# A change to a kernel

A Trainium2 kernel in raw Bass. Each change is traced through the code before it is run; then its result is given, and at the end why.

## The inputs

From the reference program:

~~~python
D_MODEL = 1024
BATCH = 1
SEQ = 1024
DEPTH = 1
DEC_BATCH = 8
DEC_SEQ = 8
PAST_LEN = 8192
PAGE_SIZE = 128
W_LRU = D_MODEL
LRU_BLOCKS = 8
LRU_BW = W_LRU // LRU_BLOCKS
CONV_W = 4
RG_C = 8.0
GLA_HEADS = 4
GLA_DK = (D_MODEL // 2) // GLA_HEADS
GLA_DV = D_MODEL // GLA_HEADS
GATE_RANK = 16
GATE_NORM = 16.0
CHUNK = 64
IN_SIZES = [W_LRU, W_LRU, GLA_HEADS * GLA_DK, GLA_HEADS * GLA_DK,
            GLA_HEADS * GLA_DV, GLA_HEADS * GLA_DV, GATE_RANK, 2 * D_MODEL]
N_IN = sum(IN_SIZES)
IN_SPLITS = [int(s) for s in np.cumsum(IN_SIZES)[:-1]]
EPS = 1e-6
kernel_name = "hawk_gla_parallel_gated_step"
_drawn_inputs = setup_inputs
def setup_inputs(seed: int = 0) -> dict:
    key = jax.random.key(seed)
    ks = jax.random.split(key, 24)
    nrm = lambda k_, shape, s: jax.random.normal(k_, shape, jnp.float32) * s
    u = jax.random.uniform(ks[9], (DEPTH, W_LRU), jnp.float32, 0.9, 0.999)
    s = u ** (1.0 / RG_C)
    lam = jnp.log(s) - jnp.log1p(-s)
    return {
        "x_prompt": nrm(ks[0], (BATCH, SEQ, D_MODEL), 1.0),
        "x_sample": nrm(ks[1], (DEC_BATCH, DEC_SEQ, D_MODEL), 1.0),
        "state_lru_h": nrm(ks[2], (DEPTH, DEC_BATCH, W_LRU), 0.5),
        "state_lru_conv": nrm(ks[3], (DEPTH, DEC_BATCH, CONV_W - 1, W_LRU), 1.0),
        "state_gla": nrm(ks[4], (DEPTH, DEC_BATCH, GLA_HEADS, GLA_DK, GLA_DV), 0.5),
        "norm_g": 1.0 + nrm(ks[5], (DEPTH, D_MODEL), 0.01),
        "w_in": nrm(ks[6], (DEPTH, D_MODEL, N_IN), D_MODEL ** -0.5),
        "conv_w": nrm(ks[7], (DEPTH, CONV_W, W_LRU), CONV_W ** -0.5),
        "conv_b": nrm(ks[8], (DEPTH, W_LRU), 0.01),
        "w_r": nrm(ks[10], (DEPTH, LRU_BLOCKS, LRU_BW, LRU_BW), LRU_BW ** -0.5),
        "b_r": nrm(ks[11], (DEPTH, W_LRU), 0.01),
        "w_i": nrm(ks[12], (DEPTH, LRU_BLOCKS, LRU_BW, LRU_BW), LRU_BW ** -0.5),
        "b_i": nrm(ks[13], (DEPTH, W_LRU), 0.01),
        "lam": lam,
        "w_a2": nrm(ks[14], (DEPTH, GATE_RANK, GLA_HEADS * GLA_DK), GATE_RANK ** -0.5),
        "b_a": nrm(ks[15], (DEPTH, GLA_HEADS * GLA_DK), 0.01),
        "gla_norm_g": 1.0 + nrm(ks[16], (DEPTH, GLA_HEADS * GLA_DV), 0.01),
        "w_lru_o": nrm(ks[17], (DEPTH, W_LRU, D_MODEL), W_LRU ** -0.5),
        "w_gla_o": nrm(ks[18], (DEPTH, GLA_HEADS * GLA_DV, D_MODEL), (GLA_HEADS * GLA_DV) ** -0.5),
        "b_merge": nrm(ks[19], (DEPTH, 2 * D_MODEL), 0.01),
        "w_out": nrm(ks[20], (DEPTH, D_MODEL, D_MODEL), D_MODEL ** -0.5),
        "final_norm_g": 1.0 + nrm(ks[21], (D_MODEL,), 0.01),
    }
def setup_inputs(seed=0):
    import zlib
    import numpy as np
    out = dict(_drawn_inputs(seed))
    spreads = {}
    factors = {'norm_g': 3.746,
     'b_r': 38.698,
     'b_i': 26.418,
     'b_a': 24.294,
     'gla_norm_g': 46.607,
     'b_merge': 28.717,
     'final_norm_g': 30.141,
     'conv_b': 3.263}
    for name, (base, spread) in spreads.items():
        noise = np.random.default_rng([zlib.crc32(name.encode()), seed]).standard_normal(out[name].shape)
        drawn = base * np.exp(spread * noise) if base else spread * noise
        out[name] = __import__('jax').numpy.asarray(drawn.astype(out[name].dtype))
    for name, factor in factors.items():
        out[name] = (out[name] * factor).astype(out[name].dtype)
    return out
~~~

## The kernel

This version passes the check below. Parts that the changes do not touch are left out, as marked.

~~~python
import concourse.bass as bass
from concourse import mybir
from contextlib import ExitStack
F32 = mybir.dt.float32
F32R = mybir.dt.float32r
BF16 = mybir.dt.bfloat16
U32 = mybir.dt.uint32
U16 = mybir.dt.uint16
ALU = mybir.AluOpType
ACT = mybir.ActivationFunctionType
P = 128
D = 1024
KT = D // P
SEQ = 1024
NSEQ, SLEN = 8, 8
STOK = NSEQ * SLEN
NTOK = SEQ + STOK
PIECE = 364
PIECES = 3
TOK = PIECE * PIECES
CONV = 4
HIST = CONV - 1
# ... lines 23 to 28 left out
NCHUNK = SEQ // CHUNK
TTILES = NCHUNK + 1
# ... lines 31 to 36 left out
COL_X, COL_Z, COL_Q, COL_K, COL_V, COL_ZG = 0, D, 2 * D, 2 * D + 512, 3 * D, 4 * D
COL_A = 5 * D
COL_GA = COL_A + RANK
COL_GB = COL_GA + D
N_IN = COL_GB + D
R_CONVW, R_CONVB, R_BR, R_BI, R_LAM, R_GN, R_BM, R_BA = 0, 4, 5, 6, 7, 8, 9, 11
R_H0, R_CS = 12, 20
NROW = R_CS + NSEQ * HIST
# ... lines 45 to 66 left out
def build(nc, t, out):
    ctx = ExitStack()
    with ctx:
        base = -(-nc.sbuf_base // 32) * 32
        def at(name, shape, dt, offset):
            return nc.alloc_sbuf_tensor_at(name, shape, dt, offset=base + offset)
        TILE = TOK * 4
# ... lines 74 to 80 left out
        xn = at("xn", [P, 2, KT, TOK], F32R, o_xn)
        raw = at("raw", [P, 2, KT, P], F32, o_raw)
        whi = at("whi", [P, 2, KT, P], F32R, o_hi)
        wlo = at("wlo", [P, 2, KT, P], F32R, o_lo)
        keep = at("keep", [P, KT, TOK], F32, o_keep)
        a = [o_const]
        def take(name, shape, dt, size):
            h = at(name, shape, dt, a[0])
            a[0] += -(-size // 32) * 32
            return h
        ident = take("ident", [P, P], F32, P * 4)
        vec = take("vec", [P, KT, NROW], F32, KT * NROW * 4)
# ... lines 93 to 95 left out
        rstd = take("rstd", [P, 32], F32, 128)
        o_glaconst = a[0]
        ones = take("ones", [P, P], F32, P * 4)
        notfirst = take("notfirst", [P, TOK], BF16, TOK * 2)
# ... lines 100 to 105 left out
        alo = take("alo", [3 * A2, TOK], F32R, TILE)
        tails = at("tails", [P, KT, NTAIL], F32, o_alo)
        o_last = o_alo + -(-(PIECES - 1) * PIECE * 4 // 32) * 32
        aw = at("aw", [P, KT, A2], F32R, o_last)
        araw = at("araw", [P, KT, RANK], F32, o_alo + KT * NTAIL * 4)
        assert KT * NTAIL * 4 + KT * RANK * 4 <= o_last - o_alo and o_last + KT * A2 * 4 <= o_alo + TILE
        o_work = a[0]
        w = [o_work]
        def work(name, shape, dt, size):
            h = at(name, shape, dt, w[0])
# ... lines 116 to 118 left out
        xc = work("xc", [P, TOK], F32, TILE)
        late = at("late", [P, 2, TOK], F32, w[0])
        xcs = work("xcs", [P, 2, TOK], F32R, 2 * TILE)
        tr = work("tr", [P, TOK], F32, TILE)
        ti = work("ti", [P, TOK], F32, TILE)
        dec = work("dec", [P, TOK], F32, TILE)
        wt = work("wt", [P, TOK], F32, TILE)
        tz = work("tz", [P, TOK], F32, TILE)
        sz = work("sz", [P, TOK], F32, TILE)
        hh = work("hh", [P, TOK], F32, TILE)
        fix = work("fix", [P, NSEQ], F32, NSEQ * 4)
        graw = work("graw", [P, 2, P], F32, 2 * P * 4)
        ghi = work("ghi", [P, 2, P], F32R, 2 * P * 4)
        glo = work("glo", [P, 2, P], F32R, 2 * P * 4)
        xt = at("xt", [P, TTILES, D], F32, o_work)
# ... lines 134 to 139 stand in the diff
        qb = work("qb", [P, TOK], F32, TILE)
        kb = work("kb", [P, TOK], F32, TILE)
        gb = work("gb", [P, TOK], F32, TILE)
        skey = at("skey", [P, P], F32R, w[0])
        svhi = at("svhi", [P, DV], F32R, w[0] + P * 4)
        svlo = at("svlo", [P, DV], F32R, w[0] + (P + DV) * 4)
        dd = work("dd", [P, TOK], F32, TILE)
        qk = work("qk", [P, 2, TOK], F32, 2 * TILE)
        qks = work("qks", [P, len(SLEVELS), STOK], F32, len(SLEVELS) * STOK * 4)
        vT = work("vT", [P, TOK], F32, TILE)
        vv = work("vv", [P, TTILES, DV], F32, TTILES * DV * 4)
        att = work("att", [P, TTILES, P], F32, TTILES * P * 4)
        skeys = at("skeys", [P, NSEQ, P], F32R, w[0])
        kt = work("kt", [P, TOK], F32, TILE)
        kT = work("kT", [P, TTILES, P], F32, TTILES * P * 4)
# ... lines 155 to 157 left out
        assert w[0] <= nc.sbuf_usable_end - base and o_work + 2 * KT * TILE <= nc.sbuf_usable_end - base
        assert NTAIL * KT * 4 <= TILE
        oo = [gb, kb]
        inv = qk[:, 1, :]
        ring = [dd, kt]
        wos = at("wos", [P, 2, KT, D], F32R, o_xn)
        woraw = at("woraw", [P, D], F32, o_xn + 2 * KT * D * 4)
        mal = at("mal", [P, 2, NTOK], F32, o_glaconst)
        assert o_glaconst + 2 * NTOK * 4 <= o_work
        w[0] = o_work
        ms = (whi, wlo)
        xr = work("xr", [P, 2, D], F32, 2 * D * 4)
        yy = work("yy", [P, 2, D], F32, 2 * D * 4)
        fng = work("fng", [P, D], F32, D * 4)
        junk1 = work("junk1", [P, D], F32, D * 4)
        ylo = work("ylo", [STOK, D], F32, D * 4)
# ... lines 174 to 179 stand in the diff
            return ps[:, b + j, 0:columns(j).stop - columns(j).start]
        def slot3(b):
            return ps[:, b:b + PIECES, 0:PIECE]
        def p3(ap):
            return ap.rearrange("p (a b) -> p a b", a=PIECES)
        scratch = nc.dram_tensor("branch_a", (KT, P, TOK), F32, kind="Internal").ap()
# ... lines 186 to 192 stand in the diff
            "r_done", "i_done", "r_tanh", "i_tanh", "a_ok", "t_ok", "i_x", "a_sq", "w_ok", "m_ok", "u_ok",
            "fix_step", "h_ok", "hz_ok", "h_tail", "tails_T", "tails_ok", "tails_out",
            "act_hi", "act_lo", "ga_done", "ma_ok", "ma_out",
            "dve_passed", "pe_passed", "sp_passed", "act_passed",
            "alo_in", "alo_hi", "alo_lo", "alo_mm", "alo_first", "alo_ok", "wa2_in", "wa2_hi", "wa2_lo", "att_zero", "c_full", "c_act", "c_dve",
            "g_abs", "g_exp", "g_ln", "g_ok", "b_ok", "q_ok", "k_ok", "lev_d", "lev_e", "lev_qk", "vT_ok",
            "kt_d", "kt_e", "kt_ok", "qb_e", "qb_ok", "dlast_ok", "st_ok", "ktm_ok", "att_step", "st0_in", "st_out", "st0_out",
            "smp_hi", "smp_lo", "smask_ok", "o_sq", "sq_sum", "n_rstd", "zg_tanh", "zg_silu", "o_norm", "og0_ok", "og1_ok",
            "gb_tanh0", "gb_tanh1", "wo_in", "wo_hi", "wo_lo", "mal_in0", "mal_in1", "yb_part", "merged0", "merged1",
            "fng_in", "m_hi", "m_lo", "y_mm", "y_res", "y_sq", "y_rms", "y_rstd", "y_ok", "y_out0", "y_out1",
            "ylo_ok", "ylo_add", "yh_mm", "yh_res", "yh_sq", "yh_sum", "yh_rms",
        )}
        s_x = [sem(f"x_in{n}") for n in range(4)]
        s_raw = [sem(f"raw_in{n}") for n in range(2)]
        s_xr = [sem(f"xr_in{n}") for n in range(2)]
# ... lines 208 to 229 left out
        w_in = t["w_in"][0].rearrange("(k p) n -> p k n", p=P)
# ... lines 231 to 239 left out
        SAMPLE, LAST = 1, TTILES - 1
        def store_y(sp, n):
            dst, r0, nr = y_rows[ORDER[n]]
            if n == LAST:
                for e in range(2):
                    sp.wait_ge(s["y_ok"], n + 1 + e)
                    sp.dma_start(dst[r0:r0 + nr, e * 512:(e + 1) * 512], yy[0:nr, n % 2, e * 512:(e + 1) * 512]).then_inc(y_out[n % 2], 16)
                return
            sp.wait_ge(s["y_ok"], n + 1)
            sp.dma_start(dst[r0:r0 + nr, :], yy[0:nr, n % 2, :]).then_inc(y_out[n % 2], 16)
        block = ctx.enter_context(nc.Block())
        @block.sync
        def _(sp):
            def load_x(n):
                src, r0, nr = x_rows[n]
# ... lines 255 to 263 stand in the diff
            row(R_CONVW, t["conv_w"][0])
            for r, name in ((R_CONVB, "conv_b"), (R_BR, "b_r"), (R_BI, "b_i"), (R_LAM, "lam"), (R_GN, "gla_norm_g"), (R_BA, "b_a")):
                row(r, t[name])
            row(R_BM, t["b_merge"].rearrange("o (r d) -> (o r) d", r=2))
            row(R_H0, t["state_lru_h"][0])
# ... lines 269 to 275 stand in the diff
            def load(n, slot, src):
                sp.wait_ge(s["lo_ok"], n - 1)
                sp.sem_inc(s["sp_passed"], 1)
                sp.dma_start(raw[:, slot], src).then_inc(s_raw[slot], 16)
            def load_gates(i):
                sp.dma_start(graw[:, 0], t["w_r"][0][i]).then_inc(s["g_in"], 16)
                sp.dma_start(graw[:, 1], t["w_i"][0][i]).then_inc(s["g_in"], 16)
            sp.wait_ge(s["x_T"], TTILES)
            load_gates(0)
            sp.dma_start(araw[:, :, :], w_in[:, :, COL_A:COL_A + RANK]).then_inc(s["alo_in"], 16)
            with sp.Fori(1, KT) as i:
                load(2 * i, 0, w_in[:, :, bass.ds(i * P + COL_X, P)])
                load(2 * i + 1, 1, w_in[:, :, bass.ds(i * P + COL_Z, P)])
                sp.wait_ge(s["g_lo"], i)
                load_gates(i)
            for i in range(2):
                load(N_MIXA + i, i, w_in[:, :, COL_GA + i * P:COL_GA + (i + 1) * P])
            with sp.Fori(0, KT - 2) as i:
                load(2 * i + N_MIXA + 2, 0, w_in[:, :, bass.ds(i * P + (COL_GA + 2 * P), P)])
# ... lines 295 to 297 left out
            with sp.Fori(0, HEADS) as h:
                for j, (col, step) in enumerate(((COL_Q, P), (COL_K, P), (COL_V, DV), (COL_V + P, DV), (COL_ZG, DV), (COL_ZG + P, DV))):
                    load(6 * h + (N_GLA + j), (N_GLA + j) % 2, w_in[:, :, bass.ds(h * step + col, P)])
# ... lines 301 to 305 left out
            with sp.Fori(0, KT // 2) as i:
                for j in range(2):
                    load(2 * i + (N_GB + j), (N_GB + j) % 2, w_in[:, :, bass.ds(i * 2 * P + (COL_GB + j * P), P)])
            sp.wait_ge(s["ma_out"], 16 * KT)
            with sp.Fori(0, KT // 2) as i:
                for j in range(2):
# ... lines 312 to 316 left out
                    sp.dma_start(mal[:, j, :], scratch[2 * i + j][:, 0:NTOK]).then_inc(mal_in[j], 16)
            sp.wait_ge(s["job_done"], N_YB + KT)
            sp.dma_start(fng[:, :], t["final_norm_g"].rearrange("(o d) -> o d", o=1).to_broadcast([P, D])).then_inc(s["fng_in"], 16)
            for n in range(TTILES):
# ... lines 321 to 326 left out
            store_y(sp, TTILES - 1)
# ... lines 328 to 331 left out
        def _(pool):
            n = [0]
            def step(ins):
                n[0] += 1
                ins.then_inc(s["pool_step"], 1)
                pool.wait_ge(s["pool_step"], n[0])
            for name in STARTS_AT_ONE:
                pool.sem_inc(s[name], 1)
            step(pool.memset(ident[:, :], 0.0))
            pool.affine_select(out=ident[:, :], in_=ident[:, :], compare_op=ALU.not_equal, fill=1.0, base=0,
                               pattern=[[-1, P]], channel_multiplier=1).then_inc(s["ident_ok"], 1)
            def lo(i, c):
                pool.wait_ge(s["hi_ok"], 2 * i + (c + 1))
                pool.tensor_tensor(wlo[:, c % 2], raw[:, c % 2], whi[:, c % 2].bitcast(F32), ALU.subtract).then_inc(s["lo_ok"], 1)
# ... lines 346 to 368 left out
            step(pool.memset(notfirst[:, SEQ:NTOK].rearrange("p (n c) -> p n c", c=SLEN)[:, :, 0:1], 0.0))
            pool.memset(notfirst[:, NTOK:TOK], 0.0).then_inc(s["masks_ok"], 1)
            lo(1, 1)
            with pool.Fori(2, (N_YB + KT) // 2) as i:
                lo(i, 0)
                lo(i, 1)
        @block.tensor
        def _(pe):
            def split_product(dst, wh, wl, mh, ml, first, last):
                pe.matmul(dst, wh, mh, start=first, stop=False)
                pe.matmul(dst, wh, ml, start=False, stop=False)
                return pe.matmul(dst, wl, mh, start=False, stop=last)
            def piece(c, b, mov, j, ks=range(KT)):
                for k in ks:
                    cols = columns(j)
# ... lines 384 to 389 stand in the diff
                    ins = piece(c, b, mov, j)
                ins.then_inc(s["job_done"], 1)
            def x_transpose(n):
                nr = x_rows[n][2]
                pair = ps[:, bankX[n % 2], :]
                pe.wait_ge(s["x_scaled"], n + 1)
                if n >= 2:
                    pe.wait_ge(s["x_lo"], n - 1)
                for k in range(KT):
                    ins = pe.transpose(pair[:, k // 4, (k % 4) * P:(k % 4) * P + nr], xt[0:nr, n, k * P:(k + 1) * P],
                                       ident[0:nr, 0:nr])
                ins.then_inc(s["x_T"], 1)
# ... lines 402 to 432 stand in the diff
            pe.wait_ge(s["pad_ok"], 2)
            pe.wait_ge(s["vec_ok"], 1)
            piece(0, bankA, xn, 2).then_inc(s["job_done"], 1)
            piece(1, bankB, xn, 2).then_inc(s["job_done"], 1)
            def gate_pair(i, evacuated, gates):
                pe.wait_ge(s["xc_lo"], i + 1)
                pe.wait_ge(s["g_lo"], i + 1)
                for g in gates:
                    b = (bankA, bankB)[g]
                    if g == 0:
                        pe.wait_ge(s["x_evac"], evacuated)
                        pe.wait_ge(s["r_tanh"], i + ONE)
                    else:
                        pe.wait_ge(s["z_silu"], i + (ONE + 1))
                    for j in range(PIECES):
                        cols = columns(j)
                        ins = split_product(part_of(b, j), ghi[:, g, :], glo[:, g, :], xcs[:, 0, cols], xcs[:, 1, cols],
                                            True, True)
                    ins.then_inc(s["r_done"] if g == 0 else s["i_done"], 1)
            with pe.Fori(0, KT - 1) as i:
                pe.wait_ge(s["x_evac"], i + 1)
                pe.wait_ge(s["r_tanh"], i + ONE)
                job(i, N_LRU + 2, bankA, xn)
                gate_pair(i, i + 2, (1, 0))
                pe.wait_ge(s["i_tanh"], i + (ONE + 1))
                job(i, N_LRU + 3, bankB, xn)
            gate_pair(KT - 1, KT, (0, 1))
            pe.wait_ge(s["r_tanh"], KT + ONE)
            job(0, N_MIXA, bankA, xn)
            pe.wait_ge(s["i_tanh"], KT + ONE)
            job(0, N_MIXA + 1, bankB, xn)
            pe.wait_ge(s["ga_done"], 1)
            job(0, N_MIXA + 2, bankA, xn)
            pe.wait_ge(s["ga_done"], 2)
            with pe.Fori(0, KT - 3) as i:
                pe.wait_ge(s["ma_ok"], i + ONE)
                pe.wait_ge(s["lo_ok"], 2 * i + (N_MIXA + 4))
                for k in range(KT):
                    pe.wait_ge(s["act_lo"], k + 1)
                    piece(N_MIXA + 3, bankB, act_s, 0, range(k, k + 1))
                piece(N_MIXA + 3, bankB, act_s, 1)
                piece(N_MIXA + 3, bankB, act_s, 2).then_inc(s["job_done"], 1)
                pe.wait_ge(s["ga_done"], i + 3)
                job(i, N_MIXA + 4, bankA, xn)
# ... lines 477 to 483 left out
            for k in range(KT):
                ins = pe.transpose(ps[0:NTAIL, 6 + k // 4, (k % 4) * P:(k % 4 + 1) * P], tails[:, k, :], ident[:, :])
# ... lines 486 to 488 left out
            for j in range(PIECES):
                for k in range(KT):
                    for r in range(2):
                        ins = pe.matmul(ps[0:2 * RANK, bankA + j, 0:PIECE], aw[:, k, :], xn[:, r, k, j * PIECE:(j + 1) * PIECE],
                                        start=(k == 0 and r == 0), stop=(k == KT - 1 and r == 1))
                ins.then_inc(s["alo_mm"], 1)
            pe.wait_ge(s["masks_ok"], 1)
            pe.wait_ge(s["alo_ok"], 2)
            pe.wait_ge(s["lo_ok"], N_GLA + 1)
            piece(N_GLA, bankA, xn, 0)
            piece(N_GLA, bankA, xn, 1)
            pe.wait_ge(s["alo_ok"], PIECES)
            piece(N_GLA, bankA, xn, 2).then_inc(s["job_done"], 1)
            pe.wait_ge(s["tails_ok"], 2)
            pe.wait_ge(s["ma_ok"], KT + ONE)
            with pe.Fori(0, HEADS) as h:
# ... lines 505 to 507 left out
                def gate(j):
                    def emit(b):
                        return pe.matmul(ps[:, b, 0:PIECE], wa2[:, :], alo[:, j * PIECE:(j + 1) * PIECE], start=True, stop=True)
                    c_step(f"g{j}", emit)
                def diagonal(n):
                    def emit(b):
                        for c in range(4):
                            cols = slice((4 * n + c) * P, (4 * n + c + 1) * P)
                            ins = pe.matmul(ps[:, b, c * P:(c + 1) * P], kb[:, cols], qb[:, cols], start=True, stop=True)
# ... lines 517 to 526 left out
                def turn(n):
                    def emit(b):
                        for i in range(2):
                            ins = pe.transpose(ps[:, b, i * P:(i + 1) * P], att[:, 4 * n + 2 * i + 1, :], ident[:, :])
                        return ins
                    c_step(f"att{n}", emit)
                def sample_levels(b):
                    for l, m in enumerate(SLEVELS):
                        pe.matmul(ps[0:STOK, b, 32 * l:32 * l + 32], qks[:, l, :], half(qks[:, l, :], m, 1), start=True, stop=True)
                    return pe.matmul(ps[0:STOK, b, 128:128 + STOK], kb[:, SEQ:NTOK], qb[:, SEQ:NTOK], start=True, stop=True)
                def transposes(prefix, src, groups):
                    for name in groups:
                        g = "abc".index(name)
                        def emit(b):
                            if g == 2:
                                pe.sem_inc(s["pe_passed"], 1)
                            for n in range(4 * g, min(4 * g + 4, TTILES)):
                                nr = P if n < NCHUNK else STOK
                                ins = pe.transpose(ps[0:nr, b, (n % 4) * P:(n % 4 + 1) * P], src[:, n * P:n * P + nr], ident[:, :])
# ... lines 546 to 563 left out
                def part(c, b, j, ks=range(KT)):
                    ins = piece(N_GLA + c, b, xn, j, ks)
# ... lines 566 to 589 left out
                def mean_square(j):
                    def emit(b):
                        return pe.matmul(ps[:, b, 0:PIECE], ones[:, :], qk[:, 0, j * PIECE:(j + 1) * PIECE], start=True, stop=True)
                    c_step(f"nrm{j}", emit)
                def start_job(c):
                    pe.wait_ge(s["lo_ok"], 6 * h + (N_GLA + c + 1))
# ... lines 596 to 682 left out
            job(0, N_GB + 1, bankB, xn)
            with pe.Fori(1, KT // 2) as i:
                for j, b in ((0, bankA), (1, bankB)):
                    pe.wait_ge(gb_tanh[j], i + ONE)
                    job(i, N_GB + j, b, xn)
# ... lines 688 to 695 left out
            def out_part(slot, e, ks):
                b = (bankA, bankB)[slot]
                for k in ks:
                    ins = split_product(ps[:, b + e, :], ms[0][:, slot, k, :], ms[1][:, slot, k, :],
# ... lines 700 to 719 left out
            out_part(0, 1, (KT - 1,)).then_inc(s["y_mm"], 1)
            pe.wait_ge(merged[1], KT // 2 + ONE)
            sample_tile()
            with pe.Fori(1, NCHUNK // 2) as i:
                for slot in range(2):
                    pe.wait_ge(s["y_res"], 2 * i + (slot - 1))
                    out_tile(2 * i + slot, slot)
            pe.wait_ge(s["y_res"], NCHUNK - 1)
            pe.wait_ge(s["m_lo"], LAST + 2)
            for e in range(2):
                out_part(0, e, range(KT)).then_inc(s["yh_mm"], 1)
        @block.scalar
        def _(act):
            def hi(i, c):
                act.wait_ge(s_raw[c % 2], 16 * i + 16 * (c // 2 + 1))
# ... lines 735 to 741 stand in the diff
                nr = x_rows[n][2]
                act.wait_ge(s_x[n % 4], 16 * (n // 4 + 1))
                act.activation(junk0[0:nr, :], xt[0:nr, n, :], ACT.Square, accum_out=ssum[0:nr, n:n + 1]).then_inc(s["x_sq"], 1)
                act.wait_ge(s["x_sq"], n + 1)
                act.wait_ge(s["eps_ok"], 1)
                act.activation(rstd[0:nr, n:n + 1], ssum[0:nr, n:n + 1], ACT.Sqrt, scale=1.0 / D, bias=ssum[0:nr, 31:32]).then_inc(s["x_rms"], 1)
            def x_hi(n):
                nr = x_rows[n][2]
                act.wait_ge(s["x_T"], n + 1)
                act.activation(xn[:, 0, :, n * P:n * P + nr].rearrange("p (a c) n -> p a c n", a=2),
                               ps[:, bankX[n % 2], :].rearrange("p a (c n) -> p a c n", n=P)[:, :, :, 0:nr],
# ... lines 753 to 765 stand in the diff
            act.wait_ge(s["tiny_ok"], 1)
            act.activation(tiny[:, 0, :], tiny[:, 0, :], ACT.Exp, scale=-1.0).then_inc(s["tiny_ok"], 1)
            act.wait_ge(s["x_T"], TTILES)
            act.wait_ge(s["x_lo"], TTILES)
            def evacuate_x(i):
                act.wait_ge(s["x_tail"], i + ONE)
                act.activation(xbuf[:, HIST:HIST + 2 * PIECE].rearrange("p (a b) -> p a b", a=2), ps[:, bankA:bankA + 2, 0:PIECE], ACT.Copy)
                act.activation(xbuf[:, HIST + 2 * PIECE:XS], ps[:, bankA + 2, 0:SEQ - 2 * PIECE], ACT.Copy)
                act.activation(xbuf[:, XS:XW].rearrange("p (q n) -> p q n", q=NSEQ)[:, :, HIST:HIST + SLEN],
                               ps[:, bankA + 2, SEQ - 2 * PIECE:NTOK - 2 * PIECE].rearrange("p (q n) -> p q n", q=NSEQ),
                               ACT.Copy).then_inc(s["x_evac"], 1)
            def gate_hi(i):
                act.wait_ge(s["g_in"], 32 * (i + 1))
                act.activation(ghi[:, :, :], graw[:, :, :], ACT.Copy).then_inc(s["g_hi"], 1)
            def conv_hi(i):
                act.wait_ge(s["conv_step"], 8 * (i + 1))
                act.activation(xcs[:, 0, :], xc[:, :], ACT.Copy).then_inc(s["xc_hi"], 1)
# ... lines 783 to 786 left out
            def i_gate_tanh(i, dst):
                act.wait_ge(s["dvec_ok"], 1)
# ... lines 789 to 804 left out
            hi(0, 2)
# ... lines 806 to 808 left out
            hi(0, 3)
            conv_hi(0)
            def act_step(i):
# ... lines 812 to 815 left out
                hi(i, 4)
# ... lines 817 to 819 left out
            with act.Fori(0, KT - 2) as i:
# ... lines 821 to 823 left out
                hi(i, 5)
# ... lines 825 to 828 left out
            hi(KT - 2, 5)
# ... lines 830 to 833 left out
            act.activation(aw[:, :, 0:RANK], araw[:, :, :], ACT.Copy).then_inc(s["alo_hi"], 1)
            hi(0, N_MIXA + 2)
# ... lines 836 to 844 left out
            for k in range(3):
                act.activation(act_s[:, 0, k, :], keep[:, k, :], ACT.Copy).then_inc(s["act_hi"], 1)
            act.wait_ge(s["act_lo"], 1)
            gate_a(0, bankA, N_MIXA + 1)
            with act.Fori(3, KT) as i:
                act.activation(act_s[:, 0, i, :], keep[:, i, :], ACT.Copy).then_inc(s["act_hi"], 1)
            act.wait_ge(s["act_lo"], 3)
            gate_a(1, bankB, N_MIXA + 2)
            hi(0, N_MIXA + 3)
            gate_a(2, bankA, N_MIXA + 3)
            hi(0, N_MIXA + 4)
            act.wait_ge(s["act_lo"], KT)
            with act.Fori(0, KT - 3) as i:
                hi(i, N_MIXA + 5)
                store_a(i)
                gate_a(i + 3, bankA, 2 * i + (N_MIXA + 5))
                hi(i, N_MIXA + 6)
            hi(0, N_MIXA + 2 * KT - 1)
            store_a(KT - 3)
            hi(0, N_MIXA + 2 * KT)
            store_a(KT - 2)
            hi(0, N_MIXA + 2 * KT + 1)
            store_a(KT - 1)
            act.wait_ge(s["tails_T"], 1)
            for j in range(PIECES):
                act.wait_ge(s["alo_mm"], j + 1)
                for r in (0, 2):
                    ins = act.activation(alo[r * A2:(r + 1) * A2, j * PIECE:(j + 1) * PIECE], ps[0:A2, bankA + j, 0:PIECE], ACT.Copy)
                ins.then_inc(s["alo_first"], 1)
            act.wait_ge(s["ma_out"], 16 * KT)
            for n in range(2):
                act.activation(trow[:, n * 512:(n + 1) * 512], ps[0:NTAIL, 6 + n, :], ACT.Copy).then_inc(s["tails_ok"], 1)
# ... lines 877 to 880 left out
            def wa2_high(h):
                act.wait_ge(s["wa2_in"], 96 * h + 96)
                act.activation(wa2[:, :], wa2_raw[:, :], ACT.Copy).then_inc(s["wa2_hi"], 1)
            def act_head(h, last):
# ... lines 885 to 888 left out
                def token_tiles(prefix, dst, groups):
                    for name in groups:
                        g = "abc".index(name)
                        full(prefix + name)
                        if g < 2:
                            act.activation(dst(4 * g, 4, P), ps[:, bank(prefix + name), :].rearrange("p (c n) -> p c n", n=P),
                                           ACT.Copy).then_inc(s["c_act"], 1)
                        else:
                            act.activation(dst(8, 1, STOK), ps[0:STOK, bank(prefix + name), 0:P].rearrange("p (c n) -> p c n", n=P),
                                           ACT.Copy).then_inc(s["c_act"], 1)
                def level_exp(l):
                    m = LEVELS[l]
                    n = SEQ if m > SLEVELS[0] else NTOK
# ... lines 902 to 907 left out
                act.activation(p3(qb[:, :]), slot3(bankA), ACT.Copy, scale=float(DK) ** -0.5).then_inc(s["q_ok"], 1)
                hi(3 * h, N_GLA + 2)
                act.wait_ge(s["og0_ok"], h + ONE)
                for j in range(PIECES):
                    full(f"g{j}")
                    act.sem_inc(s["act_passed"], 1)
                    act.activation(gb[:, j * PIECE:(j + 1) * PIECE], ps[:, bank(f"g{j}"), 0:PIECE], ACT.Identity,
# ... lines 915 to 923 left out
                act.activation(p3(kb[:, :]), slot3(bankB), ACT.Copy).then_inc(s["k_ok"], 1)
                level_exp(0)
                level_exp(1)
                hi(3 * h, N_GLA + 3)
# ... lines 928 to 931 left out
                act.activation(p3(vT[:, :]), slot3(bankA), ACT.Copy).then_inc(s["vT_ok"], 1)
                hi(3 * h, N_GLA + 4)
# ... lines 934 to 943 left out
                act.activation(p3(vT[:, :]), slot3(bankB), ACT.Copy).then_inc(s["vT_ok"], 1)
                hi(3 * h, N_GLA + 5)
                token_tiles("vt1", value1, "a")
                act.activation(dlast[:, 0:NCHUNK], gb[:, CHUNK - 1:SEQ:CHUNK], ACT.Exp, scale=1.0 / GATE_NORM)
                act.activation(dlast[:, NCHUNK:NCHUNK + NSEQ], gb[:, SEQ + SLEN - 1:NTOK:SLEN], ACT.Exp, scale=1.0 / GATE_NORM).then_inc(s["dlast_ok"], 1)
                act.wait_ge(s["kt_d"], h + 1)
                act.activation(kt[:, 0:NTOK], kt[:, 0:NTOK], ACT.Exp, scale=1.0 / GATE_NORM).then_inc(s["kt_e"], 1)
# ... lines 951 to 955 left out
                hi(3 * h, N_GLA + 6)
                token_tiles("kT", key, "abc")
                for n in range(2):
                    full(f"att{n}")
                    act.activation(att[:, 4 * n + 1:4 * n + 4:2, :], ps[:, bank(f"att{n}"), 0:2 * P].rearrange("p (c n) -> p c n", n=P),
                                   ACT.Copy).then_inc(s["c_act"], 1)
                act.wait_ge(s["qb_ok"], h + 1)
                act.wait_ge(*emptied(h, "kTc"))
                act.activation(skey[0:STOK, :], kT[0:STOK, NCHUNK, :], ACT.Copy)
                for r in range(2):
                    ins = act.activation(svhi[r * STOK:(r + 1) * STOK, :], vv[0:STOK, NCHUNK, :], ACT.Copy)
# ... lines 967 to 970 left out
                for g in range(2):
                    for d in range(VH):
                        full(f"O{g}{d}")
                        act.activation(oo[d][:, g * 512:(g + 1) * 512], ps[:, bank(f"O{g}{d}"), :], ACT.Copy).then_inc(s["c_act"], 1)
                def squares(cols):
                    for d in range(VH):
                        act.activation(qk[:, d, cols], oo[d][:, cols], ACT.Square).then_inc(s["o_sq"], 1)
                act.wait_ge(*emptied(h, "O11"))
                squares(slice(0, SEQ))
                hi(3 * h, N_GLA + 7)
                full("Os")
                act.activation(oo[0][:, SEQ:NTOK], ps[:, bank("Os"), 0:STOK], ACT.Copy)
                act.activation(oo[1][:, SEQ:NTOK], ps[:, bank("Os"), STOK:2 * STOK], ACT.Copy).then_inc(s["c_act"], 1)
                act.wait_ge(*emptied(h, "Os"))
                squares(slice(SEQ, TOK))
# ... lines 986 to 988 left out
                for j in range(PIECES):
                    full(f"nrm{j}")
                    act.activation(inv[:, j * PIECE:(j + 1) * PIECE], ps[:, bank(f"nrm{j}"), 0:PIECE], ACT.Ln,
# ... lines 992 to 1004 left out
            def gated_hi(i):
                act.activation(act_s[:, 0, i, :], keep[:, i, :], ACT.Copy).then_inc(s["act_hi"], 1)
            def gate_b(i, j):
# ... lines 1008 to 1011 left out
                hi(i, N_GB + j + 2)
# ... lines 1013 to 1021 left out
            def w_out_hi(i, j):
                act.wait_ge(s["wo_in"], 32 * i + 16 * (j + 1))
                act.activation(wos[:, 0, 2 * i + j, :], woraw[:, :], ACT.Copy).then_inc(s["wo_hi"], 1)
            with act.Fori(0, KT // 2 - 1) as i:
                for j in range(2):
                    w_out_hi(i, j)
                    act.wait_ge(s["job_done"], 2 * i + (N_YB + j + 1))
                    hi(i, N_YB + j + 2)
            for j in range(2):
                w_out_hi(KT // 2 - 1, j)
            def merged_hi(n):
# ... lines 1033 to 1035 left out
                ins = act.activation(ms[0][:, n % 2, :, 0:nr], keep[:, :, r0:r0 + nr], ACT.Copy)
                if n == SAMPLE:
                    ins = act.activation(ms[1][:, n % 2, :, 0:nr], keep[:, :, r0:r0 + nr], ACT.Copy)
# ... lines 1039 to 1042 left out
            act.activation(ms[0][:, 0, 0:KT - 1, :], keep[:, 0:KT - 1, 0:P], ACT.Copy).then_inc(s["m_hi"], 1)
            act.wait_ge(s["job_done"], N_YB + KT)
            act.wait_ge(merged[1], KT // 2 + ONE)
            act.activation(ms[0][:, 0, KT - 1, :], keep[:, KT - 1, 0:P], ACT.Copy).then_inc(s["m_hi"], 1)
            for n in range(LAST):
                nr = x_rows[ORDER[n]][2]
                merged_hi(n + 1)
                if n == SAMPLE:
                    act.wait_ge(s["y_mm"], n + 1)
                    act.activation(ylo[:, :].rearrange("p (a b) -> p a b", a=2), ps[STOK:P, bankB:bankB + 2, :], ACT.Copy,
                                   scale=0.25).then_inc(s["ylo_ok"], 1)
                act.wait_ge(s["y_res"], n + 1)
                act.activation(junk1[0:nr, :], yy[0:nr, n % 2, :], ACT.Square, accum_out=ssum[0:nr, 16 + n:17 + n]).then_inc(s["y_sq"], 1)
                act.wait_ge(s["y_sq"], n + 1)
                act.activation(rstd[0:nr, 16 + n:17 + n], ssum[0:nr, 16 + n:17 + n], ACT.Sqrt, scale=1.0 / D,
                               bias=ssum[0:nr, 31:32]).then_inc(s["y_rms"], 1)
            for e in range(2):
                act.wait_ge(s["yh_res"], e + 1)
                act.activation(junk1[:, e * 512:(e + 1) * 512], yy[:, LAST % 2, e * 512:(e + 1) * 512], ACT.Square,
                               accum_out=ssum[:, 16 + LAST + e:17 + LAST + e]).then_inc(s["yh_sq"], 1)
            act.wait_ge(s["yh_sq"], 2)
            act.wait_ge(s["yh_sum"], 1)
            act.activation(rstd[:, 16 + LAST:17 + LAST], ssum[:, 17 + LAST:18 + LAST], ACT.Sqrt, scale=1.0 / D,
                           bias=ssum[:, 16 + LAST:17 + LAST]).then_inc(s["yh_rms"], 1)
# ... lines 1067 to 1076 stand in the diff
                dve.wait_ge(s["x_hi"], n + 1)
                for a in range(2):
                    ks = slice(a * KT // 2, (a + 1) * KT // 2)
                    ins = dve.tensor_tensor(xn[:, 1, ks, cols], ps[:, bankX[n % 2], :].rearrange("p a (c n) -> p a c n", n=P)[:, a, :, 0:nr],
                                            xn[:, 0, ks, cols].bitcast(F32), ALU.subtract)
                ins.then_inc(s["x_lo"], 1)
            def x_scale(n):
                nr = x_rows[n][2]
                dve.wait_ge(s["x_rms"], n + 1)
# ... lines 1086 to 1092 stand in the diff
                x_lo(n)
                if n + 2 < TTILES:
                    x_scale(n + 2)
                if n == 4:
                    dve.wait_ge(s["rows_T"], 1)
                    dve.tensor_copy(vec[:, :, :], ps[:, bankR, 0:KT * NROW].rearrange("p (k r) -> p k r", k=KT)).then_inc(s["vec_ok"], 1)
            n_tiny = [2]
            def tiny_step(ins):
                n_tiny[0] += 1
                ins.then_inc(s["tiny_ok"], 1)
                dve.wait_ge(s["tiny_ok"], n_tiny[0])
            dve.wait_ge(s["tiny_ok"], 2)
            e, r, q, mx, v = (tiny[:, n, :] for n in range(5))
            tiny_step(dve.tensor_scalar(r, e, 2.0, None, ALU.add))
            tiny_step(dve.reciprocal(r, r))
            tiny_step(dve.tensor_tensor(e, e, r, ALU.mult))
# ... lines 1109 to 1118 left out
            dve.tensor_scalar(dvec[:, :, V_BMA:V_BMB + 1], vec[:, :, R_BM:R_BM + 2], 0.5, None, ALU.mult).then_inc(s["dvec_ok"], 1)
            dve.wait_ge(s["x_T"], TTILES)
            dve.memset(xbuf[:, 0:HIST], 0.0)
            dve.memset(xc[:, NTOK:TOK], 0.0)
            hist = xbuf[:, XS:XW].rearrange("p (q n) -> p q n", q=NSEQ)
            def conv(i):
                dve.tensor_copy(hist[:, :, 0:HIST], vec[:, i, R_CS:NROW].rearrange("p (q n) -> p q n", q=NSEQ)).then_inc(s["hist_ok"], 1)
# ... lines 1126 to 1129 left out
                xcq = xc[:, SEQ:NTOK].rearrange("p (q n) -> p q n", q=NSEQ)
# ... lines 1131 to 1161 left out
            def recurrence(i, gate, ti, dec):
                first_a = dec[:, SEQ:NTOK:SLEN]
                first_u = ti[:, SEQ:NTOK:SLEN]
# ... lines 1165 to 1178 left out
                dve.tensor_copy(tails[:, i, T_H + 1:T_H + 1 + NSEQ], hh[:, SEQ + SLEN - 1:NTOK:SLEN]).then_inc(s["h_tail"], 1)
# ... lines 1180 to 1215 left out
            for j in range(PIECES):
                cols = slice(j * PIECE, (j + 1) * PIECE)
                dve.wait_ge(s["alo_first"], j + 1)
                dve.tensor_tensor(alo[A2:2 * A2, cols], ps[0:A2, bankA + j, 0:PIECE], alo[0:A2, cols].bitcast(F32),
# ... lines 1220 to 1222 left out
            dve.wait_ge(s["masks_ok"], 1)
# ... lines 1224 to 1231 left out
            def dve_head(h, last):
                def full(name):
                    dve.wait_ge(s["c_full"], full_at(h, name))
                def distance(l):
                    m = LEVELS[l]
                    n = SEQ if m > SLEVELS[0] else NTOK
# ... lines 1238 to 1240 left out
                    dve.tensor_tensor(ring[l % 2][:, 0:n].rearrange("p (n m) -> p n m", m=2 * m), v,
                                      v[:, :, m - 1:m].to_broadcast([P, n // (2 * m), 2 * m]), ALU.subtract).then_inc(s["lev_d"], 1)
                def level_operands(l):
# ... lines 1244 to 1248 left out
                    if m in SLEVELS:
                        dst = qks[:, SLEVELS.index(m), :]
                        dve.tensor_tensor(half(dst, m, 0), half(kb[:, SEQ:NTOK], m, 0), half(src[:, SEQ:NTOK], m, 0), ALU.mult)
                        dve.tensor_tensor(half(dst, m, 1), half(qb[:, SEQ:NTOK], m, 1), half(src[:, SEQ:NTOK], m, 1), ALU.mult)
# ... lines 1253 to 1262 left out
                def keep_level(l):
# ... lines 1264 to 1266 left out
                    for w in range(2):
                        dst = att[:, w:NCHUNK:2, :].rearrange("p i (q h m) -> p i q h m", h=2, m=m)[:, :, :, 1 - w, :]
                        mask = lmask[:, l, w, :].bitcast(U16).rearrange("p (o q m) -> p o q m", o=1, m=m).to_broadcast([P, PAIRS, 64 // m, m])
# ... lines 1270 to 1272 left out
                def keep_diagonal(n):
                    full(f"dg{n}")
                    order(f"dg{n}")
                    mask = ident[:, :].bitcast(U32).rearrange("p (o m) -> p o m", o=1).to_broadcast([P, 4, P])
# ... lines 1277 to 1294 left out
                for l in range(1, len(LEVELS)):
# ... lines 1296 to 1298 left out
                    if l == len(LEVELS) - 2:
                        dve.wait_ge(s["lev_qk"], h * len(LEVELS) + (l + 1))
                        for c0, c1, n in ((0, SEQ, CHUNK), (SEQ, NTOK, SLEN)):
                            v = gb[:, c0:c1].rearrange("p (c n) -> p c n", n=n)
                            ins = dve.tensor_tensor(kt[:, c0:c1].rearrange("p (c n) -> p c n", n=n),
                                                    v[:, :, n - 1:n].to_broadcast([P, (c1 - c0) // n, n]), v, ALU.subtract)
# ... lines 1305 to 1308 left out
                dve.tensor_tensor(kt[:, 0:NTOK], kt[:, 0:NTOK], kb[:, 0:NTOK], ALU.mult).then_inc(s["kt_ok"], 1)
# ... lines 1310 to 1317 left out
                dve.copy_predicated(att[0:STOK, NCHUNK, 0:STOK], ident[0:STOK, 0:STOK].bitcast(U32),
# ... lines 1319 to 1343 left out
                dve.tensor_tensor(skeys[:, :, :], skey[:, :].bitcast(F32).rearrange("p (o n) -> p o n", o=1).to_broadcast([P, NSEQ, P]),
                                  smask[:, :].rearrange("p (q o) -> p q o", o=1).to_broadcast([P, NSEQ, P]), ALU.mult).then_inc(s["ktm_ok"], 1)
                def add_squares(m):
                    cols = (slice(0, SEQ), slice(SEQ, TOK))[m]
                    dve.wait_ge(s["o_sq"], 4 * h + (2 * m + 2))
                    dve.tensor_tensor(qk[:, 0, cols], qk[:, 0, cols], qk[:, 1, cols], ALU.add).then_inc(s["sq_sum"], 1)
# ... lines 1350 to 1383 left out
            def merge(i, j):
# ... lines 1385 to 1392 left out
                dve.tensor_tensor(tile[:, 0:NTOK], tile[:, 0:NTOK], mal[:, j, :], ALU.add).then_inc(merged[j], 1)
            def first_lo(m):
                ks = (slice(0, KT - 1), slice(KT - 1, KT))[m]
# ... lines 1396 to 1414 left out
            for n in range(LAST):
# ... lines 1416 to 1434 left out
                r = rstd[0:nr, 16 + n:17 + n]
# ... lines 1436 to 1438 left out
            halves = [slice(e * 512, (e + 1) * 512) for e in range(2)]
# ... lines 1440 to 1442 left out
            for e in range(2):
                dve.wait_ge(s["yh_mm"], e + 1)
                dve.scalar_tensor_tensor(y[:, halves[e]], ps[:, bankA + e, :], 0.25, xr[:, LAST % 2, halves[e]], ALU.mult, ALU.add).then_inc(s["yh_res"], 1)
                if e == 0:
                    dve.wait_ge(s["yh_sq"], 1)
                    dve.tensor_scalar(ssum[:, 16 + LAST:17 + LAST], ssum[:, 16 + LAST:17 + LAST], 1.0 / D, EPS, ALU.mult, ALU.add).then_inc(s["yh_sum"], 1)
            dve.wait_ge(s["yh_rms"], 1)
            r = rstd[:, 16 + LAST:17 + LAST]
            dve.reciprocal(r, r).then_inc(s["y_rstd"], 1)
            dve.wait_ge(s["y_rstd"], TTILES)
            for e in range(2):
                dve.scalar_tensor_tensor(y[:, halves[e]], y[:, halves[e]], r, fng[:, halves[e]], ALU.mult, ALU.mult).then_inc(s["y_ok"], 1)
INPUTS = ["x_prompt", "x_sample", "state_lru_h", "state_lru_conv", "state_gla", "norm_g", "w_in", "conv_w", "conv_b",
          "w_r", "b_r", "w_i", "b_i", "lam", "w_a2", "b_a", "gla_norm_g", "w_lru_o", "w_gla_o", "b_merge", "w_out",
          "final_norm_g"]
OUTPUTS = [(1, SEQ, D), (NSEQ, SLEN, D), (1, 1, D), (1, 1, HIST, D), (1, 1, HEADS, DK, DV),
           (1, NSEQ, D), (1, NSEQ, HIST, D), (1, NSEQ, HEADS, DK, DV)]
# ... lines 1460 to 1473 left out
~~~

## The check

Each version is built for the chip and then run in the instruction-level simulator with its race detector on. The run must end, and the outputs must be finite and agree with the reference within bounds. A version can fail by a data race, a semaphore race, a deadlock, NaN or inf, wrong values, a read of memory that it has not written, or a refusal by the build. The simulator fills memory that was never written with NaN and refuses most reads of bytes that still belong to an earlier tile.

## Change 1, to the kernel above

~~~diff
--- before.py
+++ after.py
@@ -134,6 +134,8 @@
         ngb = at("ngb", [P, D], F32, o_work + TTILES * D * 4)
         junk0 = at("junk0", [P, D], F32, o_work + (TTILES + 1) * D * 4)
         rows = at("rows", [NROW, D], F32, o_work + (TTILES + 2) * D * 4)
+        ngr = at("ngr", [1, D], F32, o_work + (TTILES + 3) * D * 4)
+        one = at("one", [1, P], F32, o_work + (TTILES + 4) * D * 4)
         act_s = at("act_s", [P, 2, KT, TOK], F32R, o_work)
         trow = at("trow", [NTAIL, D], F32, o_keep)
         w[0] = o_work
@@ -174,6 +176,7 @@
         ps = ctx.enter_context(nc.psum_tensor("ps", [P, 8, 512], F32))
         bankA, bankB = 0, 3
         bankX, bankR = (slice(6, 8), slice(4, 6)), 2
+        NG_BANKS = slice(1, 4, 2)
         def columns(j):
             return slice(j * PIECE, min((j + 1) * PIECE, NTOK))
         def part_of(b, j):
@@ -186,7 +189,7 @@
         def sem(name):
             return ctx.enter_context(nc.semaphore(name))
         s = {n: sem(n) for n in (
-            "rows_in", "ng_in", "ident_ok", "rows_T", "vec_ok", "dvec_ok", "tiny_ok", "masks_ok", "pool_step",
+            "rows_in", "ng_in", "one_ok", "ng_mm", "ng_ok", "ident_ok", "rows_T", "vec_ok", "dvec_ok", "tiny_ok", "masks_ok", "pool_step",
             "x_sq", "x_rms", "x_rstd", "x_scaled", "x_T", "x_hi", "x_lo", "pad_ok", "eps_ok",
             "hi_ok", "lo_ok", "job_done",
             "g_in", "g_hi", "g_lo", "x_evac", "hist_ok", "conv_step", "x_tail", "xc_hi", "xc_lo", "z_tanh", "z_silu",
@@ -255,9 +258,10 @@
                 sp.dma_start(xt[0:nr, n, :], src[r0:r0 + nr, :]).then_inc(s_x[n % 4], 16)
             load_x(0)
             load_x(1)
+            sp.dma_start(raw[:, 0], w_in[:, :, COL_X:COL_X + P]).then_inc(s_raw[0], 16)
             load_x(2)
-            sp.dma_start(raw[:, 0], w_in[:, :, COL_X:COL_X + P]).then_inc(s_raw[0], 16)
             load_x(3)
+            sp.dma_start(raw[:, 1], w_in[:, :, COL_Z:COL_Z + P]).then_inc(s_raw[1], 16)
             def row(r, ap):
                 sp.dma_start(rows[r:r + ap.shape[0], 0:ap.shape[1]], ap).then_inc(s["rows_in"], 16)
             sp.wait_ge(s["pad_ok"], 1)
@@ -269,7 +273,6 @@
             row(R_CS, t["state_lru_conv"][0].rearrange("b k w -> (b k) w"))
             sp.wait_ge(s["x_sq"], 1)
             load_x(4)
-            sp.dma_start(raw[:, 1], w_in[:, :, COL_Z:COL_Z + P]).then_inc(s_raw[1], 16)
             for n in range(5, TTILES):
                 sp.wait_ge(s["x_sq"], n - 3)
                 load_x(n)
@@ -384,6 +387,11 @@
                     ins = split_product(part_of(b, j), whi[:, c % 2, k, :], wlo[:, c % 2, k, :],
                                         mov[:, 0, k, cols], mov[:, 1, k, cols], k == 0, k == KT - 1)
                 return ins
+            def token_columns(n):
+                cols = slice(n * P, min((n + 1) * P, PIECE))
+                for k in range(KT):
+                    split_product(ps[:, bankA, cols], whi[:, 0, k, :], wlo[:, 0, k, :], xn[:, 0, k, cols], xn[:, 1, k, cols],
+                                  k == 0, k == KT - 1)
             def job(i, c, b, mov):
                 pe.wait_ge(s["lo_ok"], 2 * i + (c + 1))
                 for j in range(PIECES):
@@ -402,31 +410,42 @@
             def keep_busy(count):
                 for _ in range(count):
                     pe.transpose(ps[:, bankA, 0:P], ident[:, :], ident[:, :])
+            pe.wait_ge(s["one_ok"], 1)
+            pe.wait_ge(s["ng_in"], 16)
+            for e in range(2):
+                ins = pe.matmul(ps[:, NG_BANKS, :][:, e, :], one[:, :], ngr[:, e * 512:(e + 1) * 512], start=True, stop=True)
+            ins.then_inc(s["ng_mm"], 1)
             pe.wait_ge(s["ident_ok"], 1)
-            keep_busy(36)
-            for n in range(4):
-                x_transpose(n)
-                keep_busy(8 if n < 3 else 2)
-            pe.wait_ge(s["rows_in"], 16 * 10)
-            for k in range(KT):
-                ins = pe.transpose(ps[:, bankR, k * NROW:(k + 1) * NROW], rows[:, k * P:(k + 1) * P], ident[0:NROW, 0:NROW])
-            ins.then_inc(s["rows_T"], 1)
+            keep_busy(14)
+            x_transpose(0)
+            keep_busy(6)
+            x_transpose(1)
+            keep_busy(8)
+            pe.wait_ge(s["lo_ok"], 1)
+            for n in range(3):
+                pe.wait_ge(s["x_lo"], n + 1)
+                token_columns(n)
+                if n < 2:
+                    x_transpose(n + 2)
+                if n == 1:
+                    pe.wait_ge(s["rows_in"], 16 * 10)
+                    for k in range(KT):
+                        ins = pe.transpose(ps[:, bankR, k * NROW:(k + 1) * NROW], rows[:, k * P:(k + 1) * P], ident[0:NROW, 0:NROW])
+                    ins.then_inc(s["rows_T"], 1)
             FIRST, SECOND = range(KT // 2), range(KT // 2, KT)
-            pe.wait_ge(s["x_lo"], 3)
-            pe.wait_ge(s["lo_ok"], 1)
-            piece(0, bankA, xn, 0, FIRST)
             x_transpose(4)
-            piece(0, bankA, xn, 0, SECOND)
-            x_transpose(5)
+            pe.wait_ge(s["ng_ok"], 1)
+            pe.wait_ge(s["x_scaled"], 2)
             pe.wait_ge(s["lo_ok"], 2)
             piece(1, bankB, xn, 0, FIRST)
+            x_transpose(5)
+            piece(1, bankB, xn, 0, SECOND)
             x_transpose(6)
-            piece(1, bankB, xn, 0, SECOND)
-            x_transpose(7)
             pe.wait_ge(s["x_lo"], 6)
             piece(0, bankA, xn, 1, FIRST)
+            x_transpose(7)
+            piece(0, bankA, xn, 1, SECOND)
             x_transpose(8)
-            piece(0, bankA, xn, 1, SECOND)
             pe.wait_ge(s["x_lo"], TTILES - 1)
             piece(1, bankB, xn, 1)
             pe.wait_ge(s["x_lo"], TTILES)
@@ -735,7 +754,7 @@
                 if not isinstance(i, int) or c >= 2:
                     act.wait_ge(s["job_done"], 2 * i + (c - 1))
                 act.activation(whi[:, c % 2], raw[:, c % 2], ACT.Copy).then_inc(s["hi_ok"], 1)
-            act.dma_start(ngb[:, :], t["norm_g"][0:1, :].to_broadcast([P, D])).then_inc(s["ng_in"], 16)
+            act.dma_start(ngr[:, :], t["norm_g"][0:1, :]).then_inc(s["ng_in"], 16)
             act.wait_ge(s["eps_ok"], 1)
             act.activation(rstd[:, 31:32], ssum[:, 31:32], ACT.Sqrt)
             def x_rms(n):
@@ -753,13 +772,15 @@
                                ACT.Copy).then_inc(s["x_hi"], 1)
             x_rms(0)
             x_rms(1)
+            hi(0, 0)
             for n in range(TTILES):
                 x_hi(n)
+                if n == 0:
+                    act.wait_ge(s["x_scaled"], 2)
+                    act.activation(ngb[:, :].rearrange("p (a b) -> p a b", a=2), ps[:, NG_BANKS, :], ACT.Copy).then_inc(s["ng_ok"], 1)
                 if n + 2 < TTILES:
                     x_rms(n + 2)
                 if n == 1:
-                    hi(0, 0)
-                if n == 3:
                     hi(0, 1)
             act.wait_ge(s["vec_ok"], 1)
             act.activation(tiny[:, 0, :], vec[:, :, R_LAM], ACT.Abs).then_inc(s["tiny_ok"], 1)
@@ -1067,10 +1088,11 @@
         @block.vector
         def _(dve):
             dve.memset(ssum[:, 31:32], EPS).then_inc(s["eps_ok"], 1)
+            dve.memset(ps[:, bankA + 2:bankB + 3:3, NTOK - 2 * PIECE:PIECE], 0.0)
+            dve.memset(one[:, :], 1.0).then_inc(s["one_ok"], 1)
             dve.memset(rows[:, :], 0.0).then_inc(s["pad_ok"], 1)
-            dve.memset(xn[:, :, :, NTOK:TOK].bitcast(F32), 0.0)
-            dve.memset(ps[:, bankA + 2:bankB + 3:3, NTOK - 2 * PIECE:PIECE], 0.0).then_inc(s["pad_ok"], 1)
-            dve.wait_ge(s["ng_in"], 16)
+            dve.memset(xn[:, :, :, NTOK:TOK].bitcast(F32), 0.0).then_inc(s["pad_ok"], 1)
+            dve.wait_ge(s["ng_mm"], 1)
             def x_lo(n):
                 nr = x_rows[n][2]
                 cols = slice(n * P, n * P + nr)
@@ -1086,7 +1108,12 @@
                 dve.reciprocal(rstd[0:nr, n:n + 1], rstd[0:nr, n:n + 1]).then_inc(s["x_rstd"], 1)
                 dve.wait_ge(s["x_rstd"], n + 1)
                 tile = xt[0:nr, n, :]
-                dve.scalar_tensor_tensor(tile, tile, rstd[0:nr, n:n + 1], ngb[0:nr, :], ALU.mult, ALU.mult).then_inc(s["x_scaled"], 1)
+                if n == 2:
+                    dve.wait_ge(s["ng_ok"], 1)
+                gains = ngb[0:nr, :]
+                if n < 2:
+                    tile, gains = tile.rearrange("p (a b) -> p a b", a=2), ps[0:nr, NG_BANKS, :]
+                dve.scalar_tensor_tensor(tile, tile, rstd[0:nr, n:n + 1], gains, ALU.mult, ALU.mult).then_inc(s["x_scaled"], 1)
             x_scale(0)
             x_scale(1)
             for n in range(TTILES):
~~~

### Trace

1. Hunks in order.
- Allocation: adds `ngr` [1, D] at `o_work + 12*4096` and `one` [1, P] at `o_work + 13*4096` (`PAIRS`, eight `dlast` chunks and `bankX` use point to TTILES = 9).
- `NG_BANKS = slice(1, 4, 2)`: PSUM banks 1 and 3.
- New semaphores `one_ok`, `ng_mm`, `ng_ok`.
- SP: both first `raw` loads move earlier; `s_raw[0]`, `s_raw[1]`.
- SP: the old `raw[:, 1]` load after `load_x(4)` goes.
- PE: `token_columns(n)` computes piece 0 of job 0 in bank 0, one column range at a time.
- PE: broadcast matmul `one` × `ngr` into banks 1 and 3; transposes, `rows` transposes (bank 2) and pieces reordered.
- ACT: DMA of `norm_g` into `ngr`; `ng_in`.
- ACT: `hi(0, 0)` and `hi(0, 1)` move earlier; banks 1 and 3 are copied to `ngb`; `ng_ok`.
- DVE: the PSUM memset moves up and loses its increment; `one` memset; `pad_ok` moves to the `xn` memset; waits on `ng_mm`.
- DVE: `x_scale` reads gains from PSUM for n < 2, from `ngb` later.

2. Space. `xt` covers 0 to 36864, `ngb` to 40960, `junk0` to 45056, `rows` to 49152, `ngr` to 53248, `one` to 53760. `act_s` at the same base is 2·8·4368 = 69888 bytes and is asserted to fit. In the `work` chain, `xc` and the following tiles overlay this range; their printed DVE memsets come after `x_T` ≥ 9, which follows the broadcast matmul on PE. The new tensors are dead by then.

3. Broadcast matmul. `one` is written by the DVE memset (`one_ok`), `ngr` by the ACT DMA (`ng_in` 16); PE waits on both. K = 1, M = 128, N = 512 fp32: one bank per matmul, e = 0 into bank 1, e = 1 into bank 3, each with `start=True`. `ng_mm` sits on the second; the Trainium skill, "TensorE: Matmul & The Clock Gate", states that matmuls start and end in program order, so the increment covers both.

4. Readers of banks 1 and 3. DVE waits `ng_mm` ≥ 1, then `x_scale(0)` and `x_scale(1)` read them with one PSUM input, shapes [128, 2, 512] on both sides. ACT copies them after `act.wait_ge(s["x_scaled"], 2)`, so ACT's read follows DVE's two reads and, through them, the matmul. `x_scale(2)` waits `ng_ok` before reading `ngb`; later ones follow that wait. PE overwrites bank 3 in `piece(1, bankB, xn, 0, FIRST)` after `ng_ok` ≥ 1 and `x_scaled` ≥ 2, and bank 1 in `piece(0, bankA, xn, 1, FIRST)` later still. Each access to these banks has its wait.

5. Deadlock? ACT: `x_rms(0)`, `x_rms(1)`, `hi(0, 0)` (needs `s_raw[0]` 16, issued with no wait), `x_hi(0)` (`x_T` 1), then `x_scaled` 2. DVE gives `x_scaled` 1 and 2 from `x_rms` 1, 2 and `ng_mm`. PE: transposes 0 and 1, `lo_ok` 1 (Pool after `hi_ok` 1), `x_lo` 1, `token_columns(0)`, `x_transpose(2)` needing `x_scaled` 3. DVE: `x_lo(0)`, `x_scale(2)` needing `x_rms` 3 and `ng_ok`, both given by ACT after `x_hi(0)`. n = 1: `x_lo` 2, `x_transpose(3)` needs `x_scaled` 4, from `x_rms(3)` after `x_hi(1)`. `rows_in` 160 depends on `pad_ok` 1 only. `hi(0, 1)` needs `s_raw[1]` 16, also unconditional. `x_lo` 6 needs `x_T` 6, given by transpose 5; `vec_ok` comes at n = 4 after `rows_T`. The last, `x_lo` 9, needs `x_T` 9 from transpose 8. No cycle appears. The Pool's placement of `lo(0, 0)` and `lo(0, 1)` is left out.

6. `token_columns`. Columns 0:128, 128:256, 256:364, each after `x_lo` ≥ n+1, which covers `xn` hi (through `x_hi`) and lo for those tokens. Each group runs all 24 matmuls before the next `start=True`. The Trainium skill, "PSUM — Partial Sum Buffer", states that such a start clears the written-bits of the bank but leaves data. No group is open when another starts in bank 0, and `keep_busy` ends before n = 0, so all 364 columns keep their sums. Piece 1 reads tokens 364:728 after `x_lo` 6 (768 tokens); piece 0 of bank B follows `x_lo` 3.

7. `pad_ok` counts. The `rows` memset gives 1, the `xn` memset gives 2. SP waits 1, PE waits 2; the totals agree with before.

8. The moved PSUM memset. `bankA + 2:bankB + 3:3` is 2:6:3, banks 2 and 5, columns 360:364. It now carries no increment. Who else touches these banks? PE writes bank 5 in `x_transpose(1)` (`bankX[1]` = banks 4, 5; k = 6 writes columns 256:384, including 360:364) and bank 2 in the `rows` transposes (columns 0:352, same bank). In the old code `x_transpose(1)` was ordered only through `x_scaled`, a later DVE increment, and the `rows` transposes through `pad_ok` 1 came before the memset and reached it through `x_scaled` too. So the race detector already accepted a later DVE increment as covering an earlier DVE write. Now PE's very first wait is `one_ok`, on the instruction directly after the memset in the DVE queue, which the PSUM page calls strict FIFO; `x_scaled` 1 and 2 and `pad_ok` 2 follow as well. The page does not state completion order for VectorE outright; the closing evidence is several later DVE increments, with DVE's own waits in between, before any PE write to banks 2 or 5.

9. Bank 2 values. Columns 360:364 stay 0 from the memset; `rows` transposes stop at 352; the `vec` copy reads bank 2 after `rows_T`, and piece 2 overwrites it after `vec_ok`. Bank 5 columns 360:364 hold finite transposed data, as before. Banks 1 and 3 are read later only in 0:364, fully written by pieces.

10. `s_raw` and `s_x` counts. Each `raw` slot gets one DMA before `hi` waits 16; the next load on a slot waits `lo_ok`. `s_x` waits are unchanged. `hi(0, 0)` writes `whi[:, 0]` with no earlier reader. Banks 4 to 7 keep the `x_lo` ≥ n−1 guard in `x_transpose`.

11. Weighing. No fault follows from the printed lines. The riskiest new access is PE's overwrite of banks 3 and 1 while ACT or DVE reads the gains, closed by `pe.wait_ge(s["ng_ok"], 1)` and `pe.wait_ge(s["x_scaled"], 2)`. Next is the memset without its own increment, covered by `one_ok` and `x_scaled`; a data race there is the possible remainder. The forecast is a pass.

Verdict before the run: it passes the check (chance of passing: 77 in 100).

### Result

The version passed the check. It also gave the right result on a Trainium2 chip.

## Why change 1 passed

A near version failed with a data race:

~~~text
PsumBankConflict: PSUM bank conflict (core 0): DVE READ(ps) and the earlier Activation READ(ps) both use PSUM bank 1, partitions 0-31, and nothing orders them: the earlier instruction is Activation instruction #7 and engine DVE is only synchronized with Activation instructions through #4.
Prior Instruction I-3350 : ACT Activation wait:S[ng_mm]>=1 out=[dt.float32@ngb_86_set:[[1024, 128], [1, 1024]]] in=[dt.float32@ps_set+512:[[4096, 128], [1024, 2], [1, 512]], 0, 1, 0] func=ActivationFunctionType.Copy  update:S[ng_ok]++1
[cut]
~~~

From that version to this one:

~~~diff
--- before.py
+++ after.py
@@ -773,9 +773,10 @@
             x_rms(0)
             x_rms(1)
-            act.wait_ge(s["ng_mm"], 1)
-            act.activation(ngb[:, :].rearrange("p (a b) -> p a b", a=2), ps[:, NG_BANKS, :], ACT.Copy).then_inc(s["ng_ok"], 1)
             hi(0, 0)
             for n in range(TTILES):
                 x_hi(n)
+                if n == 0:
+                    act.wait_ge(s["x_scaled"], 2)
+                    act.activation(ngb[:, :].rearrange("p (a b) -> p a b", a=2), ps[:, NG_BANKS, :], ACT.Copy).then_inc(s["ng_ok"], 1)
                 if n + 2 < TTILES:
                     x_rms(n + 2)
@@ -1088,8 +1089,8 @@
         def _(dve):
             dve.memset(ssum[:, 31:32], EPS).then_inc(s["eps_ok"], 1)
+            dve.memset(ps[:, bankA + 2:bankB + 3:3, NTOK - 2 * PIECE:PIECE], 0.0)
             dve.memset(one[:, :], 1.0).then_inc(s["one_ok"], 1)
             dve.memset(rows[:, :], 0.0).then_inc(s["pad_ok"], 1)
-            dve.memset(xn[:, :, :, NTOK:TOK].bitcast(F32), 0.0)
-            dve.memset(ps[:, bankA + 2:bankB + 3:3, NTOK - 2 * PIECE:PIECE], 0.0).then_inc(s["pad_ok"], 1)
+            dve.memset(xn[:, :, :, NTOK:TOK].bitcast(F32), 0.0).then_inc(s["pad_ok"], 1)
             dve.wait_ge(s["ng_mm"], 1)
             def x_lo(n):
~~~

Banks 1 and 3 (`NG_BANKS`) have two readers. DVE takes its gains from `ps[0:nr, NG_BANKS, :]` in `x_scale(0)` and `x_scale(1)`, and ACT copies the same banks into `ngb`. The deciding rule is in the Trainium skill, "PSUM — Partial Sum Buffer": two engines on one bank and quadrant at once collide, reads against reads included, and colliding readers mostly get wrong data.

The line that keeps it right is `act.wait_ge(s["x_scaled"], 2)` before the copy. `x_scaled` reaches 2 when the second DVE read completes. From n = 2 on, DVE reads `ngb` after `ng_ok`.

In the near version the copy waited only on `act.wait_ge(s["ng_mm"], 1)`, the count DVE also waits on, so one matmul released both readers. The message shows this. I-3350 carries `wait:S[ng_mm]>=1` and reads `ps_set+512` in two rows 1024 apart, which are banks 1 and 3. It is Activation instruction #7, and DVE is synchronized only through #4. The DVE read is not named; it is likely the `scalar_tensor_tensor` of `x_scale(0)`, whose ACT wait is `x_rms` 1, given before the copy. The message and the skill page agree. The near version on a chip: not run.

The trace in hindsight. Step 4 decided it by quoting `act.wait_ge(s["x_scaled"], 2)` between the DVE and ACT reads. Step 11 ranked PE's overwrite as riskiest; the near version failed on the two reads.

Step 9 is false in "read later only in 0:364": `ps[:, bankA + e, :]` with e = 1 reads bank 1, and `ps[STOK:P, bankB:bankB + 2, :]` reads bank 3, over all 512 columns. `out_part` writes bank 1 whole before that read. The read of bank 3 follows `sample_tile()`, whose body is left out, so there only the passing run shows that the outcome stands.

Step 1 inferred TTILES = 9, and step 5 rested on left-out Pool lines. Step 8 is false as worded where it says that the old `rows` transposes came before the memset: `pad_ok` 1 came before it, and the transposes came after it, behind the `x_scaled` waits. Step 8 leaned on the old code; the race detector accepted the memset without its own increment.

To carry over. When a change gives one PSUM bank and quadrant two readers on ScalarE and VectorE, check that one is ordered after the other, as by a wait on its completion increment. Both waiting on the producing matmul leaves the reads unordered, and reads of one bank and quadrant collide.
